# A change to a kernel

A Trainium2 kernel in raw Bass. Each change is traced through the code before it is run; then its result is given, and at the end why.

## The inputs

From the reference program:

~~~python
D_MODEL = 1024
BATCH = 1
SEQ = 1024
DEPTH = 1
MEM_LEN = 256
EPS = 1e-6
D_MIX = D_MODEL
D_CONV = D_MIX // 2
CONV_HEADS = 8
CONV_WIDTH = 31
D_SSM = D_MIX - D_CONV
SSM_GROUP = 16
N_SSM_GROUPS = D_SSM // SSM_GROUP
SSM_STATE = 64
N_XHEADS = 4
XHEAD_DIM = D_MODEL // N_XHEADS
N_EXPERT_GROUPS = 4
EXPERTS_PER_GROUP = 8
N_EXPERTS = N_EXPERT_GROUPS * EXPERTS_PER_GROUP
TOP_K = 2
D_EXPERT = D_MODEL // 2
MOE_BLOCK = 128
kernel_name = "hymba_conformer_s5_hmoe_block"
~~~

The reference program's inputs, by name, type and shape:

~~~text
x: float32 [1, 1024, 1024]
mem: float32 [1, 256, 1024]
norm_mix_w: float32 [1, 1024]
w_in: float32 [1, 1024, 1536]
conv_w: float32 [1, 31, 512]
conv_b: float32 [1, 512]
conv_ln_w: float32 [1, 512]
conv_ln_b: float32 [1, 512]
ssm_A_re: float32 [1, 32, 64]
ssm_A_im: float32 [1, 32, 64]
ssm_log_dt: float32 [1, 32]
ssm_B_re: float32 [1, 32, 64, 16]
ssm_B_im: float32 [1, 32, 64, 16]
ssm_C_re: float32 [1, 32, 16, 64]
ssm_C_im: float32 [1, 32, 16, 64]
ssm_D: float32 [1, 32, 16]
ssm_glu_w: float32 [1, 32, 16, 32]
w_out: float32 [1, 1024, 1024]
norm_x_w: float32 [1, 1024]
norm_mem_w: float32 [1, 1024]
xq_w: float32 [1, 1024, 1024]
xk_w: float32 [1, 1024, 1024]
xv_w: float32 [1, 1024, 1024]
xo_w: float32 [1, 1024, 1024]
norm_ffn_w: float32 [1, 1024]
router_group_w: float32 [1, 1024, 4]
router_group_b: float32 [1, 4]
router_expert_w: float32 [1, 1024, 32]
router_expert_b: float32 [1, 4, 8]
moe_w1: float32 [1, 32, 1024, 512]
moe_w3: float32 [1, 32, 1024, 512]
moe_w2: float32 [1, 32, 512, 1024]
final_norm_w: float32 [1024]
~~~

## The kernel

This version passes the check below. Parts that the changes do not touch are left out, as marked.

~~~python
from contextlib import ExitStack
import numpy as np
import concourse.bass as bass
from concourse import mybir
F32 = mybir.dt.float32
F32R = mybir.dt.float32r
I32 = mybir.dt.int32
ALU = mybir.AluOpType
ACT = mybir.ActivationFunctionType
AX = mybir.AxisListType
P = 128
KB = 1024
# ... lines 13 to 22 left out
def hymba_layer(nc, x, mem, norm_mix_w, w_in, conv_w, conv_b, conv_ln_w, conv_ln_b,
# ... lines 24 to 27 left out
    _, S, D = x.shape
    M = mem.shape[1]
    TAPS, DC = conv_w.shape[1:]
    G, NS, CH = B_re.shape[1:]
    NG = router_group_w.shape[2]
    NE = router_expert_w.shape[2]
    EPG = NE // NG
    F = moe_w1.shape[3]
    EPS = 1e-6
    NT = S // P
    KD = D // P
    KC = DC // P
# ... lines 40 to 42 left out
    HD = D // NH
# ... lines 44 to 46 left out
    Q4 = KC
    GQ = P // CH
    PQ = GQ // 2
# ... lines 50 to 56 stand in the diff
    xn_rows = nc.dram_tensor("xn_rows", (S, D), F32, kind="Internal").ap()
    y_rows = nc.dram_tensor("y_rows", (2 * S, D), F32, kind="Internal").ap()
    base = (nc.sbuf_base + 63) // 64 * 64
    def sb(name, kb, shape, dt=F32):
        return nc.alloc_sbuf_tensor_at(name, shape, dt, offset=base + int(kb * KB))
    slab = [sb(f"slab{i}", 16 * i, [P, KD, BANK]) for i in range(3)]
    h = sb("h", 48, [P, NT, D])
# ... lines 64 to 70 left out
    mem_rows = sb("mem_rows", 68, [P, MT, D])
    xT = sb("xT", 80, [P, KD, S])
# ... lines 73 to 76 left out
    conv_acc = yT[:, KC:KD, :]
    c_raw = sb("c_raw", 112, [CH, 2, G * NS])
    PAD = TAPS - 1
    conv_in = sb("conv_in", 128, [P, KC, S + PAD])
    squares = sb("squares", 128, [P, 2, KC, BANK])
    u_perm = sb("u_perm", 144.5, [P, Q4, T, NC])
    b_raw = sb("b_raw", 144.5, [P, 2, NP, CH])
    rows_raw = sb("rows_raw", 146.5, [P, P])
# ... lines 85 to 91 stand in the diff
    phase = [sb("phase0", 172.5, [P, 2, PQ, NC]), sb("phase1", 44, [P, 2, PQ, NC])]
    bpow = sb("bpow", 176.5, [P, 2, PQ, P])
    kern = sb("kern", 180.5, [P, GQ, CH])
# ... lines 95 to 100 left out
    at = [195.25]
    def small(name, shape, dt=F32):
        n = int(np.prod(shape[1:])) * 4
        t = sb(name, at[0], shape, dt)
        at[0] += (n + 31) // 32 * 32 / KB
        assert base + at[0] * KB <= nc.sbuf_usable_end, (name, at[0])
# ... lines 107 to 109 left out
    par = small("par", [P, 5 * KD + 4 * KC])
# ... lines 111 to 117 left out
    stat = small("stat", [P, 3, NT])
# ... lines 119 to 132 left out
    xs = [sb("xs0", 40, [P, D]), sb("xs1", 88, [P, D])]
# ... lines 134 to 146 left out
    at[0] = 160.5
    def late(name, shape, dt=F32):
        n = int(np.prod(shape[1:])) * 4
        t = sb(name, at[0], shape, dt)
        at[0] += (n + 31) // 32 * 32 / KB
        assert at[0] <= 195.25, name
# ... lines 153 to 155 left out
    iota_n = late("iota_n", [P, P])
    assign_no = late("assign_no", [P, 2, NT])
# ... lines 158 to 166 left out
    rank = late("rank", [P, NT, NE])
    over = late("over", [P, NE, 7])
# ... lines 169 to 179 stand in the diff
    rows_of_block = late("rows_of_block", [P, 2, NB], I32)
    meta = late("meta", [P, MAXOV + 1], I32)
    gidx = [late(f"gidx{i}", [P, 1], I32) for i in range(2)]
    sidx = [late(f"sidx{i}", [P, 1], I32) for i in range(2)]
    fin_w = sb("fin_w", 203.25, [P, D])
    NRAW, NSPLIT = 6, 4
    HALF = KD // 2
    raw = [sb(f"raw{i}", 8 * i, [P, HALF, F]) for i in range(NRAW)]
    SPLIT_AT = (128, 144, 96, 112)
    w_hi = [sb(f"w_hi{i}", at_kb, [P, HALF, F], F32R) for i, at_kb in enumerate(SPLIT_AT)]
    w_lo = [sb(f"w_lo{i}", at_kb + 8, [P, HALF, F], F32R) for i, at_kb in enumerate(SPLIT_AT)]
    xg = [sb(f"xg{i}", 80 + 4 * i, [P, D]) for i in range(2)]
# ... lines 192 to 196 left out
    hid_hi = sb("hid_hi", 180, [P, KF, P], F32R)
    hid_lo = sb("hid_lo", 182, [P, KF, P], F32R)
# ... lines 199 to 206 stand in the diff
    bank_full = [sem(f"bank_full{i}") for i in range(8)]
    bank_free = [sem(f"bank_free{i}") for i in range(8)]
    bank_uses = [0] * 8
    use_of = {}
    consts_ready = sem("consts_ready")
    pool_step = sem("pool_step")
# ... lines 213 to 218 stand in the diff
    x_in = [sem(f"x_in{t}") for t in range(NT)]
    mem_in = sem("mem_in")
# ... lines 221 to 267 left out
    xn_out = [sem("xn_out0"), sem("xn_out1")]
# ... lines 269 to 273 left out
    sel_ready = sem("sel_ready")
    sel_used = sem("sel_used")
    class Norm:
        def __init__(self, name, *more):
            self.squares, self.var, self.root, self.rstd = (
                sem(f"{name}_{x}") for x in ("squares", "var", "root", "rstd"))
            if "scaled" in more:
                self.scaled = sem(f"{name}_scaled")
            if "stored" in more:
                self.stored = sem(f"{name}_stored")
    nx, nf = (Norm(n, "scaled", "stored") for n in ("nx", "nf"))
    nm, n1 = (Norm(n, "scaled") for n in ("nm", "n1"))
    n2 = Norm("n2")
    raw_in = [sem(f"raw_in{i}") for i in range(6)]
    hi_ready = sem("hi_ready")
    lo_ready = sem("lo_ready")
    piece_used = sem("piece_used")
    xg_in = [sem("xg_in0"), sem("xg_in1")]
    y_sent = [sem("y_sent0"), sem("y_sent1")]
    gidx_ready = sem("gidx_ready")
    sidx_ready = sem("sidx_ready")
    xg_turned = sem("xg_turned")
# ... lines 296 to 306 left out
    xg_clear = sem("xg_clear")
    rows_moved = sem("rows_moved")
    y_in = [sem(f"y_in{i}") for i in range(NY)]
    comb = sem("comb")
    out_ready = sem("out_ready")
    out_stored = [sem("out_stored0"), sem("out_stored1")]
    def full(eng, key):
        b, n = use_of[key]
        eng.wait_ge(bank_full[b], n)
        return bank[b]
    def wait_for(eng, s, n):
        if not (isinstance(n, int) and n <= 0):
            eng.wait_ge(s, n)
    def linker(eng, step):
        count = [0]
        def link(ins):
            count[0] += 1
            ins.then_inc(step, 1)
            eng.wait_ge(step, count[0])
# ... lines 326 to 328 left out
    slabs = [(w_in[0], 0, 0, None), (w_in[0], BANK, 1, None), (w_in[0], 2 * BANK, 2, None),
             (xk_w[0], 0, 0, ("g", KC - 1, 1)), (xk_w[0], BANK, 1, ("g", KC - 1, 1)),
# ... lines 331 to 340 left out
    with nc.Block() as block:
        @block.tensor
        def _(pe):
            def take(*banks):
                for b in banks:
                    if bank_uses[b]:
                        pe.wait_ge(bank_free[b], bank_uses[b])
            def give(b, ins, key):
                bank_uses[b] += 1
                use_of[key] = (b, bank_uses[b])
                ins.then_inc(bank_full[b], 1)
# ... lines 352 to 358 stand in the diff
                pe.wait_ge(norm.scaled, t + 1)
                take(*banks)
                for c in range(KD):
                    last = turn(bank[banks[c // 4]][:, (c % 4) * P:(c % 4 + 1) * P], src[:, c * P:(c + 1) * P])
                    if c == 3:
                        give(banks[0], last, (key, t, 0))
                bank_uses[banks[1]] += 1
# ... lines 366 to 372 stand in the diff
            give(2, last, "a_raw")
            pe.wait_ge(late_params_in, 16 * 3)
            for ri in range(2):
                for p in range(NP):
# ... lines 377 to 387 stand in the diff
                            last = nc.tensor.matmul(bank[b][:], slab[w][:, k, i * P:(i + 1) * P],
                                                    xT[:, k, half * BANK:(half + 1) * BANK],
# ... lines 390 to 392 left out
            for i in range(KC):
                for half in range(2):
                    b = 4 + half
                    take(b)
                    for k in range(KD):
                        last = nc.tensor.matmul(bank[b][:], slab[2][:, k, i * P:(i + 1) * P],
                                                xT[:, k, half * BANK:(half + 1) * BANK],
                                                start=(k == 0), stop=(k == KD - 1))
                    give(b, last, ("u", i, half))
            for t in range(MT):
                turn_rows(nm, mem_rows[:, t, :], t, (6, 7), "m")
            def setup(q):
# ... lines 405 to 410 left out
                for g2 in range(2):
                    take(g2)
                    rows = slice(g2 * NS, (g2 + 1) * NS)
# ... lines 414 to 439 left out
            def chunk_outputs(q):
# ... lines 441 to 444 left out
                for p in PAIRS:
# ... lines 446 to 448 left out
                    for ri in range(2):
                        for g2 in range(2):
                            rows = slice(g2 * NS, (g2 + 1) * NS)
# ... lines 452 to 479 left out
            def channel_means(src, ready, key):
                for half in range(2):
                    pe.wait_ge(ready, half + 1 if ready is not conv_done else KC)
# ... lines 483 to 525 left out
            pe.wait_ge(yconv_ready, KC)
# ... lines 527 to 556 left out
            for s in range(NT + 2):
# ... lines 558 to 588 left out
                if 0 <= t:
                    pe.wait_ge(nf.stored, t + 1)
# ... lines 591 to 609 left out
            give(1, nc.tensor.matmul(bank[1][:, 0:NT * NE], ones[:], mask, start=True, stop=True), "total")
            take(2)
            pe.wait_ge(sel_ready, 1)
# ... lines 613 to 615 left out
            last.then_inc(sel_used, 1)
            bank_uses[2] += 1
            take(*range(8))
            def turn_tokens(b, n, i):
                pe.wait_ge(xg_in[b], 16 * n)
# ... lines 621 to 623 left out
                last.then_inc(xg_turned, 1)
            def piece_ready(j, k):
                pe.wait_ge(hi_ready, 12 * j + k + 1)
                pe.wait_ge(lo_ready, 12 * j + k + 1)
                return w_hi[k % NSPLIT], w_lo[k % NSPLIT]
            def up(j, k, b, out, half):
# ... lines 630 to 634 left out
                last.then_inc(piece_used, 1)
# ... lines 636 to 640 left out
            def down(j, k, i):
# ... lines 642 to 644 left out
                for part in range(2):
# ... lines 646 to 653 left out
                    last.then_inc(piece_used, 1)
# ... lines 655 to 666 left out
            def next_block(j, s, final=False):
                i, b, k = 2 * j + 1 + s, 1 - s, 4 + 6 * s
                tokens_ready(i)
                up(j, k, b, bank[2][:], 0)
                turn_hidden(i - 1)
                up(j, k + 1, b, bank[2][:], 1)
                down(j, k + 2, i - 1)
                if not final:
                    turn_tokens(s, j + 2, i + 1)
                up(j, k + 4, b, bank[3][:], 0)
                up(j, k + 5, b, bank[3][:], 1)
# ... lines 678 to 682 left out
            for s in range(2):
                next_block(0, s)
            with pe.Fori(1, NE // 2 - 1) as j:
                for s in range(2):
                    next_block(j, s)
            next_block(NE // 2 - 1, 0, final=True)
            last_down(NE // 2 - 1)
            further = pe.value_load(meta[0:1, MAXOV:MAXOV + 1], min_val=0, max_val=MAXOV)
            with pe.Fori(0, MAXOV // 2) as o:
                with pe.If(2 * o < further):
                    turn_tokens(0, NE // 2 + o + 1, NE + 2 * o)
                    first_block(NE // 2 + o)
                    next_block(NE // 2 + o, 0, final=True)
                    last_down(NE // 2 + o)
        @block.sync
        def _(sp):
            def load_slab(n):
                w, c0, place, after = slabs[n]
                if after:
# ... lines 702 to 713 stand in the diff
            load_slab(3)
            load_slab(4)
# ... lines 716 to 740 left out
            for t in range(NT):
                sp.dma_start(h[:, t, :], x_rows[t]).then_inc(x_in[t], 16)
# ... lines 743 to 753 left out
            def load_half(j, k, weights, e, half):
                for part in (hi_ready, lo_ready):
                    wait_for(sp, part, 12 * j + k - NRAW + 1)
                n = HALF * F
                sp.dma_start(raw[k % NRAW][:].rearrange("p c f -> p (c f)"),
                             weights[bass.ds(e, 1)].rearrange("o (p c) f -> p (o c f)", p=P)
                             [:, half * n:(half + 1) * n]).then_inc(raw_in[k % NRAW], 16)
            def load_first(j, e):
                for k, (w, half) in enumerate(((w1, 0), (w1, 1), (w3, 0), (w3, 1))):
                    load_half(j, k, w, e, half)
            def load_next(j, s, e, before):
                for k, (w, n, half) in enumerate(((w1, e, 0), (w1, e, 1), (w2, before, 0), (w2, before, 1),
# ... lines 766 to 770 left out
            for half in range(2):
                full(sp, ("h2", NT - 1, half))
            load_first(0, 0)
            full(sp, ("h2T", NT - 2, 1))
            sp.wait_ge(xn_out[0], 16 * NT // 2)
            for s in range(2):
                load_next(0, s, 1 + s, s)
            with sp.Fori(1, NE // 2 - 1) as j:
                for s in range(2):
# ... lines 780 to 787 stand in the diff
                    e0, e1 = (sp.value_load(meta[0:1, bass.ds(2 * o + b, 1)], min_val=0, max_val=NE - 1)
                              for b in range(2))
# ... lines 790 to 792 left out
            sp.dma_start(fin_w[:], final_norm_w.partition_broadcast(P)).then_inc(final_w_in, 16)
# ... lines 794 to 800 left out
        def _(pool):
            link = linker(pool, pool_step)
            link(nc.gpsimd.memset(ident[:], 0.0))
# ... lines 804 to 812 stand in the diff
            for g in range(GQ):
                for e in range(2):
# ... lines 815 to 817 left out
            pool.wait_ge(nx.squares, NT)
            nc.gpsimd.memset(conv_in[:, :, 0:PAD], 0.0).then_inc(v_ready, 1)
            pool.wait_ge(nx.scaled, NT)
# ... lines 821 to 852 left out
            def tables(q):
# ... lines 854 to 878 left out
                for k, w in enumerate((1, 2, 4)):
# ... lines 880 to 887 left out
                for k in range(7):
                    w = 1 << k
                    power_up([e[:, ri, :, w:2 * w] for ri in range(2)], [e[:, ri, :, 0:w] for ri in range(2)],
                             [ph[:, ri, k, ps].unsqueeze(2).to_broadcast([P, PQ, w]) for ri in range(2)],
                             False, (PQ, w), phase_ready if k == 6 else None, q + 1)
            for i in range(KC):
                gated(i, 0)
                gated(i, 1)
                if i == 1:
# ... lines 897 to 905 stand in the diff
            nc.gpsimd.memset(ones[:], 1.0).then_inc(route_consts, 1)
            iota = dict(allow_small_or_imprecise_dtypes=True)
            nc.gpsimd.iota(iota_n[:], pattern=[[1, P]], base=0, channel_multiplier=0, **iota).then_inc(route_consts, 1)
# ... lines 909 to 914 stand in the diff
                    .then_inc(lo_ready, 1)
            last_token = pool.to_reg(S - 1)
            last_row = pool.to_reg(2 * S - 1)
            def fetch(b):
                pool.sem_inc(rows_moved, 1)
                nc.gpsimd.indirect_dma_start(
                    out=xg[b][:], out_offset=None, in_=xn_rows,
                    in_offset=bass.IndirectOffsetOnAxis(ap=gidx[b][:, 0:1], axis=0),
                    bounds_check=last_token, oob_is_err=False).then_inc(xg_in[b], 16)
            def send(b, i):
                pool.wait_ge(sidx_ready, i + 1)
                pool.wait_ge(yb_ready, i + 1)
                pool.sem_inc(rows_moved, 1)
                nc.gpsimd.indirect_dma_start(
# ... lines 929 to 938 stand in the diff
            for i in (2, 3):
# ... lines 940 to 991 stand in the diff
                nc.scalar.activation(scratch, src, ACT.Square, accum_out=st[:, 0, t:t + 1])\
                    .then_inc(norm.squares, 1)
# ... lines 994 to 996 left out
            def act_scale(norm, dst, src, t, st):
                act.wait_ge(norm.rstd, t + 1)
                nc.scalar.activation(dst, src, ACT.Copy, scale=st[:, 2, t:t + 1]).then_inc(norm.scaled, 1)
            act.wait_ge(x_in[0], 16)
            act_squares(nx, h[:, 0, :], 0, junk_x[:], stat)
            for t in range(NT):
                if t + 1 < NT:
                    act.wait_ge(x_in[t + 1], 16)
                    act_squares(nx, h[:, t + 1, :], t + 1, junk_x[:], stat)
                act_root(nx, t, stat)
# ... lines 1007 to 1010 left out
            act.wait_ge(nx.scaled, NT)
# ... lines 1012 to 1015 left out
            for i in range(KC):
                for half in range(2):
# ... lines 1018 to 1021 left out
                    nc.scalar.activation(conv_a[:], src[:], ACT.Copy).then_inc(conv_a_ready, 1)
                    act.wait_ge(conv_a_ready, n + 1)
                    nc.scalar.sem_inc(bank_free[half], 1)
# ... lines 1025 to 1027 left out
                    nc.scalar.sem_inc(bank_free[2 + half], 1)
            for q in range(NQ):
                for half in range(2):
                    src = full(act, ("u", q, half))
                    nc.scalar.activation(u_perm[:, q, :, half * NC // 2:(half + 1) * NC // 2],
                                         src[:].rearrange("p (c j) -> p j c", j=T), ACT.Copy).then_inc(u_ready, 1)
                    act.wait_ge(u_ready, 2 * q + half + 1)
                    nc.scalar.sem_inc(bank_free[4 + half], 1)
            for t in range(MT):
                for c in range(KD):
                    src = full(act, ("m", t, c // 4))
                    nc.scalar.activation(memT[:, c, t * P:(t + 1) * P], src[:, (c % 4) * P:(c % 4 + 1) * P], ACT.Copy,
                                         scale=par[:, 16 + c:17 + c]).then_inc(memT_ready, 1)
                    if c % 4 == 3:
                        act.wait_ge(memT_ready, t * KD + c + 1)
                        nc.scalar.sem_inc(bank_free[6 + c // 4], 1)
            def read_out(key, dst, src, ready, count, **how):
                b, _ = use_of[key]
                full(act, key)
                nc.scalar.activation(dst, src(bank[b]), how.pop("func", ACT.Copy), **how).then_inc(ready, 1)
                act.wait_ge(ready, count)
                nc.scalar.sem_inc(bank_free[b], 1)
# ... lines 1050 to 1115 left out
            def high_part(key, dst, ready, **how):
                src = full(act, key)
                nc.scalar.activation(dst, src[:], ACT.Copy, **how).then_inc(ready, 1)
# ... lines 1119 to 1141 left out
            for s in range(NT + 2):
                if s < NT:
# ... lines 1144 to 1146 left out
                    for hd in range(NH):
# ... lines 1148 to 1150 left out
                        if hd % 2:
                            act.wait_ge(exp_done, NH * s + hd + 1)
                            nc.scalar.sem_inc(bank_free[hd // 2], 1)
                if s + 1 < NT:
                    turned_high("h1T", s + 1, hT_hi, hT_hi_ready)
                if s + 2 < NT:
                    act_scale(n1, x1s[:], h[:, s + 2, :], s + 2, stat)
                t = s - 1
                if 0 <= t < NT:
# ... lines 1160 to 1162 left out
                    act_squares(nf, h[:, t, :], t, junk[:], stat)
                    act_root(nf, t, stat)
                    if t >= 2:
                        full(act, ("h2T", t - 2, 1))
                        act.wait_ge(xn_out[t % 2], 16 * (t // 2))
                    act_scale(nf, xs[t % 2][:], h[:, t, :], t, stat)
                    act.wait_ge(nf.scaled, t + 1)
                    act.dma_start(xn_rows[t * P:(t + 1) * P, :], xs[t % 2][:]).then_inc(xn_out[t % 2], 16)
                t = s - 2
                if 0 <= t:
# ... lines 1173 to 1186 stand in the diff
            def gate_of(j, k):
                act.wait_ge(piece_used, 12 * j + k)
                nc.scalar.activation(gate_act[:], bank[2][:], ACT.Silu).then_inc(gate_ready, 1)
            def hidden_high(i):
                act.wait_ge(hid_turned, i + 1)
                nc.scalar.activation(hid_hi[:].rearrange("p f n -> p (f n)"), bank[4][:], ACT.Copy)\
                    .then_inc(hid_hi_ready, 1)
            def rows_out(j, k, b):
                act.wait_ge(piece_used, 12 * j + k)
                wait_for(act, y_sent[b], 16 * j)
# ... lines 1197 to 1204 stand in the diff
                split_high(j, 5)
                tokens_high(1, 2 * j + 1)
                split_high(j, 6)
                split_high(j, 7)
            def next_block(j, s, final=False):
                i, k = 2 * j + 1 + s, 4 + 6 * s
                hidden_high(i - 1)
                split_high(j, k + 4)
                gate_of(j, k + 2)
                split_high(j, k + 5)
                split_high(j, k + 6)
                rows_out(j, k + 4, s)
                split_high(j, k + 7)
                if not final:
                    tokens_high(s, i + 1)
                    split_high(j, k + 8)
                    split_high(j, k + 9)
# ... lines 1222 to 1229 stand in the diff
            with act.Fori(1, NE // 2 - 1) as j:
                for s in range(2):
                    next_block(j, s)
            next_block(NE // 2 - 1, 0, final=True)
            last_down(NE // 2 - 1)
# ... lines 1235 to 1240 stand in the diff
            act.wait_ge(comb, 1)
            act_squares(n2, h[:, 0, :], 0, junk_f[:], stat)
            for t in range(NT):
                if t + 1 < NT:
                    act.wait_ge(comb, t + 2)
                    act_squares(n2, h[:, t + 1, :], t + 1, junk_f[:], stat)
                act_root(n2, t, stat)
        @block.vector
        def _(dve):
            link = linker(dve, dve_step)
            V = nc.vector
            def ts(out, a, s1, s2, op0, op1=ALU.bypass):
                return V.tensor_scalar(out, a, s1, s2, op0, op1)
            def stt(out, a, s, b, op0, op1):
                return V.scalar_tensor_tensor(out=out, in0=a, scalar=s, in1=b, op0=op0, op1=op1)
            def tt(out, a, b, op):
                return V.tensor_tensor(out, a, b, op)
            def frees(key, ins):
                ins.then_inc(bank_free[use_of[key][0]], 1)
            def dve_var(norm, t, st):
                dve.wait_ge(norm.squares, t + 1)
                ts(st[:, 1, t:t + 1], st[:, 0, t:t + 1], 1.0 / D, EPS, ALU.mult, ALU.add).then_inc(norm.var, 1)
            def dve_rstd(norm, t, st):
                dve.wait_ge(norm.root, t + 1)
                V.reciprocal(st[:, 2, t:t + 1], st[:, 1, t:t + 1]).then_inc(norm.rstd, 1)
            def dve_store(norm, key, dst, t, c0):
                for b in range(2):
                    src = full(dve, (key, t, b))
                    w = par[:, c0 + 4 * b:c0 + 4 * b + 4].unsqueeze(2).to_broadcast([P, 4, P])
# ... lines 1270 to 1290 stand in the diff
            full(dve, "a_raw")
            link(V.tensor_copy(t16[:, 0:3], bank[2][:, 0:3 * NP].rearrange("p (i n) -> p i n", n=NP)))
            V.sem_inc(bank_free[2], 1)
            full(dve, "c_raw")
            c_turned = bank[3][:].rearrange("p (r n h) -> p r n h", r=2, n=NP)
            link(V.tensor_copy(ct[:, 0], c_turned[:, 0]))
            link(ts(ct[:, 1], c_turned[:, 1], -1.0, None, ALU.mult))
            V.sem_inc(bank_free[3], 1)
# ... lines 1299 to 1301 left out
            def expm1_poly(out, f):
                link(ts(out, f, 1.0 / 5040, None, ALU.mult))
                for c in (1.0 / 720, 1.0 / 120, 1.0 / 24, 1.0 / 6, 0.5, 1.0):
                    link(stt(out, out, c, f, ALU.add, ALU.mult))
            link(ts(z(3), ldt, LOG2E, ROUND, ALU.mult, ALU.add))
            link(ts(z(3), z(3), ROUND, None, ALU.subtract))
# ... lines 1308 to 1324 left out
            ts(z(4), z(4), -PI_LOW, PI_LOW, ALU.max, ALU.min).then_inc(trig_in, 1)
# ... lines 1326 to 1346 left out
            dve.wait_ge(late_params_in, 16 * 3)
# ... lines 1348 to 1370 left out
            V.sem_inc(setup_ready, 1)
# ... lines 1372 to 1384 left out
            def rotate(q):
# ... lines 1386 to 1394 left out
                V.sem_inc(bank_free[6], 1)
                V.sem_inc(bank_free[7], 1)
# ... lines 1397 to 1414 left out
                V.sem_inc(states_ready, 1)
# ... lines 1416 to 1419 left out
            def gated(q):
                for jh in range(2):
# ... lines 1422 to 1428 left out
                    V.sem_inc(bank_free[use_of[("glu", q, jh, 0)][0]], 1)
# ... lines 1430 to 1432 left out
            for half in range(2):
# ... lines 1434 to 1437 left out
                V.sem_inc(bank_free[use_of[("mean", half)][0]], 1)
# ... lines 1439 to 1441 left out
            for half in range(2):
                src = full(dve, ("lnvar", half))
                ts(ln_var[:, half], src[:], EPS, None, ALU.add).then_inc(ln_v, 1)
                dve.wait_ge(ln_v, half + 1)
                V.sem_inc(bank_free[use_of[("lnvar", half)][0]], 1)
# ... lines 1447 to 1459 left out
            def low_part(key, dst, high, ready, made, counts, scale=None):
# ... lines 1461 to 1469 left out
                V.sem_inc(bank_free[use_of[key][0]], 1)
# ... lines 1471 to 1480 left out
            for t in range(NT):
                dve.wait_ge(x_in[t], 32)
                for half in range(2):
# ... lines 1484 to 1487 left out
                    V.sem_inc(bank_free[use_of[("h1", t, half)][0]], 1)
# ... lines 1489 to 1499 left out
            for s in range(NT + 2):
# ... lines 1501 to 1518 left out
                if 0 <= t < NT:
                    for half in range(2):
# ... lines 1521 to 1524 left out
                        V.sem_inc(bank_free[use_of[("h2", t, half)][0]], 1)
# ... lines 1526 to 1564 left out
            total = bank[1][:, 0:NT * NE].rearrange("p (t e) -> p t e", e=NE)
# ... lines 1566 to 1568 left out
            V.sem_inc(bank_free[1], 1)
            full(dve, "rank")
            link(tt(rank[:], bank[0][:, 0:NT * NE].rearrange("p (t e) -> p t e", e=NE), offs[:, 0:NT], ALU.add))
            V.sem_inc(bank_free[0], 1)
            further, upto_e, shift_e, first_e = ev[:, 0], ev[:, 1], ev[:, 2], ev[:, 3]
# ... lines 1574 to 1578 left out
            link(tt(shift_e, shift_e, iota_n[:, 0:NE], ALU.subtract))
            link(ts(shift_e, shift_e, float(NE - 1), float(P), ALU.add, ALU.mult))
            link(ts(first_e, iota_n[:, 0:NE], float(P), None, ALU.mult))
            link(ts(etmp[:], rank[:], float(P), None, ALU.is_ge))
            link(tt(etmp[:], etmp[:], shift_e.unsqueeze(1).to_broadcast([P, NT, NE]), ALU.mult))
            link(tt(rank[:], rank[:], etmp[:], ALU.add))
            link(tt(rank[:], rank[:], first_e.unsqueeze(1).to_broadcast([P, NT, NE]), ALU.add))
            for k in range(2):
                link(tt(etmp[:], rank[:], pick[:, k], ALU.mult))
                link(V.tensor_reduce(out=posf[:, 0, k], in_=etmp[:], axis=AX.X, op=ALU.add))
            link(V.tensor_copy(posi[:, 0], posf[:, 0]))
            link(ts(posi[:, 1], posi[:, 0], 7, None, ALU.logical_shift_right))
            link(ts(posi[:, 0], posi[:, 0], P - 1, None, ALU.bitwise_and))
            link(V.tensor_copy(posf[:], posi[:]))
            def spread(a, n):
                return a.rearrange("p k t -> p (k t)").unsqueeze(2).to_broadcast([P, 2 * NT, n])
            def count(n):
# ... lines 1596 to 1602 stand in the diff
            link(stt(slotv[:, 1], slots, -1.0, slotv[:, 0], ALU.add, ALU.add))
# ... lines 1604 to 1615 stand in the diff
                dve.wait_ge(xg_in[b], 16 * n)
                copy_rows(0, gidx[b], block, gidx_ready)
            def weigh_tokens(i):
                dve.wait_ge(xg_turned, i + 1)
                for half in range(2):
                    w = par[:, 48 + 4 * half:52 + 4 * half].unsqueeze(2).to_broadcast([P, 4, P])
# ... lines 1622 to 1628 left out
            def split_low(j, k):
                dve.wait_ge(hi_ready, 12 * j + k + 1)
                tt(w_lo[k % NSPLIT][:], raw[k % NRAW][:], w_hi[k % NSPLIT][:].bitcast(F32), ALU.subtract)\
                    .then_inc(lo_ready, 1)
            def gate_up(j, k, i):
                dve.wait_ge(gate_ready, i + 1)
                dve.wait_ge(piece_used, 12 * j + k)
# ... lines 1636 to 1656 left out
            def next_block(j, s, gather=False, final=False):
                i, k = 2 * j + 1 + s, 4 + 6 * s
                hidden_low(i - 1)
                split_low(j, k + 4)
                scatter_rows(j, s)
                split_low(j, k + 5)
                split_low(j, k + 6)
                if gather:
                    next_gather(s, j + 2, i + 3)
                if not final:
                    weigh_tokens(i + 1)
                split_low(j, k + 7)
                if not final:
                    tokens_low(s, i + 1)
                    split_low(j, k + 8)
                gate_up(j, k + 6, i)
                if not final:
                    split_low(j, k + 9)
            def last_down(j):
                hidden_low(2 * j + 1)
# ... lines 1677 to 1702 stand in the diff
            def combine(t):
                dve.wait_ge(y_in[t % NY], 16 * (t // NY + 1))
# ... lines 1705 to 1720 stand in the diff
         "ssm_D", "ssm_glu_w", "w_out", "norm_x_w", "norm_mem_w", "xq_w", "xk_w", "xv_w", "xo_w",
         "norm_ffn_w", "router_group_w", "router_group_b", "router_expert_w", "router_expert_b",
# ... lines 1723 to 1735 left out
~~~

## The check

Each version is built for the chip and then run in the instruction-level simulator with its race detector on. The run must end, and the outputs must be finite and agree with the reference within bounds. A version can fail by a data race, a semaphore race, a deadlock, NaN or inf, wrong values, a read of memory that it has not written, or a refusal by the build. The simulator fills memory that was never written with NaN and refuses most reads of bytes that still belong to an earlier tile. The race detector takes semaphore waits and drains, with what follows from them, as order. Queue order serves between TensorE's matmuls and transposes, except in the row-tile case below; on another engine it does not order a compute instruction's write after an earlier compute instruction's read, whatever the distance. It also counts as data races, when nothing orders them, two engines on one PSUM bank and 32-partition quadrant, reads included; two matmuls from different row tiles of one tiling mode into one bank and quadrant; and two Pool instructions in which different Q7 cores both read or both write the same 16 partitions, the cores being counted from each operand's start partition. A wait on an engine's compute instruction covers its earlier compute instructions. Most reads of SBUF or PSUM bytes last written under another tensor's name are refused, padding included.

## Change 1, to the kernel above

~~~diff
--- before.py
+++ after.py
@@ -50,7 +50,7 @@
     NP = G // 2
     NR = NG + NE
     MAXOV = 2 * S // P
-    NB = NE + MAXOV
+    NB = NE + MAXOV + 2
     assert CH * T == P and 2 * NS == P and NC == P and S == 2 * BANK and D == 2 * BANK
     u_bounce = nc.dram_tensor("u_bounce", (Q4, GQ, CH, T, NC), F32, kind="Internal").ap()
     y_bounce = nc.dram_tensor("y_bounce", (Q4, GQ, CH, T, NC), F32, kind="Internal").ap()
@@ -85,7 +85,7 @@
     taps_raw = sb("taps_raw", 147, [P, P])
     a_raw = sb("a_raw", 147.5, [NP, 3, P])
     dt_raw = sb("dt_raw", 149, [NP, 2])
-    xs0 = [sb(f"xs0_{i}", 150 + 4 * i, [P, D]) for i in range(2)]
+    xs0 = [sb(f"xs0_{i}", at_kb, [P, D]) for i, at_kb in enumerate((150, 154, 164.5, 168.5))]
     lift = [sb("lift0", 160.5, [P, 2, PQ, P]), sb("lift1", 32, [P, 2, PQ, P])]
     toep = [sb("toep0", 164.5, [P, GQ, P]), sb("toep1", 36, [P, GQ, P])]
     readout = [sb("readout0", 168.5, [P, 2, PQ, P]), sb("readout1", 40, [P, 2, PQ, P])]
@@ -169,11 +169,12 @@
     ev = late("ev", [P, 5, NE])
     posi = late("posi", [P, 2, 2, NT], I32)
     posf = late("posf", [P, 2, 2, NT])
-    row_of = sb("row_of", 88, [P, 2 * NT, P])
-    block_of = sb("block_of", 188, [P, 2 * NT, NB])
+    row_of = sb("row_of", 88, [P, 2 * NT, P], F32R)
+    block_of = sb("block_of", 188, [P, 2 * NT, NB], F32R)
     slotv = late("slotv", [P, 2, NB])
     ovcmp = late("ovcmp", [P, MAXOV, NE])
     ovf = late("ovf", [P, MAXOV + 1])
+    print("LATE", at[0])
     assert at[0] <= 188
     at[0] = 192
     gates = late("gates", [P, NT, 2])
@@ -199,8 +200,8 @@
     yb = [sb("yb0", 184, [P, D]), sb("yb1", 92, [P, D])]
     NY = 4
     ytile = [sb(f"ytile{i}", 80 + 8 * i, [P, 2, D]) for i in range(NY)]
-    otile = [sb(f"otile{i}", 112 + 4 * i, [P, D]) for i in range(2)]
-    junk_f = sb("junk_f", 120, [P, D])
+    otile = [sb(f"otile{i}", 112 + 4 * i, [P, D]) for i in range(4)]
+    junk_f = sb("junk_f", 128, [P, D])
     bank = [nc.alloc_psum_tensor(f"bank{i}", [P, BANK], F32) for i in range(8)]
     def sem(name):
         return nc.alloc_semaphore(name)
@@ -213,6 +214,7 @@
     dve_step = sem("dve_step")
     act_step = sem("act_step")
     params_in = sem("params_in")
+    poles_in = sem("poles_in")
     late_params_in = sem("late_params_in")
     braw_in = sem("braw_in")
     glu_in = sem("glu_in")
@@ -352,7 +354,7 @@
             def turn(out, src, n=P):
                 return nc.tensor.transpose(out, src, ident[0:n, 0:n])
             pe.wait_ge(consts_ready, 1)
-            pe.wait_ge(params_in, 16 * 12)
+            pe.wait_ge(params_in, 16 * 9)
             give(0, turn(bank[0][:, 0:48], rows_raw[0:48, :], 48), "par")
             give(1, turn(bank[1][:, 0:TAPS * KC], taps_raw[0:TAPS * KC, :], TAPS * KC), "taps")
             def turn_rows(norm, src, t, banks, key):
@@ -366,7 +368,8 @@
                 use_of[(key, t, 1)] = (banks[1], bank_uses[banks[1]])
                 last.then_inc(bank_full[banks[1]], 1)
             for t in range(NT):
-                turn_rows(nx, xs0[t % 2], t, (4, 5) if t % 2 else (6, 7), "x")
+                turn_rows(nx, xs0[t % 4], t, (4, 5) if t % 2 else (6, 7), "x")
+            pe.wait_ge(poles_in, 16 * 3)
             pe.wait_ge(consts_ready, 3)
             for i in range(3):
                 last = turn(bank[2][:, i * NP:(i + 1) * NP], a_raw[:, i, :], NP)
@@ -377,11 +380,12 @@
                     o = (ri * NP + p) * CH
                     last = turn(bank[3][:, o:o + CH], c_raw[:, ri, p * P:(p + 1) * P], CH)
             give(3, last, "c_raw")
-            pe.wait_ge(nx.stored, NT)
             for n in range(2):
                 slab_loaded(pe, n)
             for i in range(KC):
                 for half in range(2):
+                    if i == 0:
+                        pe.wait_ge(nx.stored, (half + 1) * NT // 2)
                     for w, b in ((0, half), (1, 2 + half)):
                         take(b)
                         for k in range(KD):
@@ -702,12 +706,18 @@
                     full(sp, after)
                 sp.dma_start(slab[place][:], col_major(w, c0, BANK)).then_inc(slab_in[place], 16)
             x_rows = x[0].rearrange("(t p) d -> t p d", p=P)
-            for t in range(4):
+            for t in range(NT):
                 sp.dma_start(h[:, t, :], x_rows[t]).then_inc(x_in[t], 16)
+            sp.dma_start(a_raw[:, 0, :], A_re[0].rearrange("(n g) p -> n (g p)", g=2)).then_inc(poles_in, 16)
+            sp.dma_start(a_raw[:, 1, :], A_im[0].rearrange("(n g) p -> n (g p)", g=2)).then_inc(poles_in, 16)
+            sp.dma_start(dt_raw[:], log_dt[0].rearrange("(n g) -> n g", g=2)).then_inc(poles_in, 16)
             load_slab(0)
-            for t in range(4, NT):
-                sp.dma_start(h[:, t, :], x_rows[t]).then_inc(x_in[t], 16)
             load_slab(1)
+            sp.dma_start(c_raw[:, 0, :].rearrange("h (g p) -> h g p", p=NS),
+                         C_re[0].rearrange("g h p -> h g p")).then_inc(late_params_in, 16)
+            sp.dma_start(c_raw[:, 1, :].rearrange("h (g p) -> h g p", p=NS),
+                         C_im[0].rearrange("g h p -> h g p")).then_inc(late_params_in, 16)
+            sp.dma_start(par[:, 48:56], norm_ffn_w[0].rearrange("(p c) -> p c", p=P)).then_inc(late_params_in, 16)
             load_slab(2)
             sp.wait_ge(nx.scaled, 7)
             sp.dma_start(mem_rows[:], mem[0].rearrange("(t p) d -> p t d", p=P)).then_inc(mem_in, 16)
@@ -780,8 +790,7 @@
                     load_next(j, s, 2 * j + 1 + s, 2 * j + s)
             load_next(NE // 2 - 1, 0, NE - 1, NE - 2)
             load_last(NE // 2 - 1, NE - 1)
-            full(sp, "total")
-            sp.wait_ge(gidx_ready, 1)
+            sp.wait_ge(gidx_ready, 3)
             further = sp.value_load(meta[0:1, MAXOV:MAXOV + 1], min_val=0, max_val=MAXOV)
             with sp.Fori(0, MAXOV // 2) as o:
                 with sp.If(2 * o < further):
@@ -804,9 +813,16 @@
             nc.gpsimd.affine_select(out=ident[:], in_=ident[:], compare_op=ALU.not_equal, fill=1.0, base=0,
                                     pattern=[[-1, P]], channel_multiplier=1).then_inc(consts_ready, 1)
             nc.gpsimd.memset(means[:], 1.0 / DC).then_inc(consts_ready, 1)
+            for w, r in ((norm_mix_w, 0), (norm_x_w, 8), (norm_mem_w, 16), (norm_ffn_w, 24)):
+                pool.dma_start(rows_raw[r:r + KD, :], w[0].rearrange("(c p) -> c p", p=P)).then_inc(params_in, 16)
+            for i, w in enumerate((conv_b, conv_ln_w, conv_ln_b, ssm_D.rearrange("a g c -> a (g c)"))):
+                pool.dma_start(rows_raw[32 + 4 * i:36 + 4 * i, :],
+                               w[0].rearrange("(c p) -> c p", p=P)).then_inc(params_in, 16)
+            pool.dma_start(taps_raw[0:TAPS * KC, :], conv_w[0].rearrange("k (c p) -> (k c) p", p=P))\
+                .then_inc(params_in, 16)
             for ri, b in enumerate((B_re, B_im)):
                 pool.dma_start(b_raw[:, ri], b[0].rearrange("(n g) p h -> (g p) n h", g=2)).then_inc(braw_in, 16)
-            pool.wait_ge(params_in, 16 * 12)
+            pool.wait_ge(poles_in, 16 * 3)
             nc.gpsimd.tensor_copy(a_raw[:, 2, :].rearrange("n (g p) -> n g p", g=2),
                                   dt_raw[:].unsqueeze(2).to_broadcast([NP, 2, NS])).then_inc(consts_ready, 1)
             link(nc.gpsimd.memset(glu_lhs[:], 0.0))
@@ -897,9 +913,7 @@
                     tables(0)
             for q in range(1, NQ):
                 tables(q)
-            full(pool, ("router", NT - 1))
-            for b in range(2):
-                pool.wait_ge(xn_out[b], 16 * NT // 2)
+            full(pool, ("s", NT - 1, 1))
             link(nc.gpsimd.memset(upper[:], 1.0))
             nc.gpsimd.affine_select(out=upper[:], in_=upper[:], compare_op=ALU.is_gt, fill=0.0, base=0,
                                     pattern=[[1, P]], channel_multiplier=-1).then_inc(route_consts, 1)
@@ -909,6 +923,8 @@
             nc.gpsimd.iota(assign_no[:], pattern=[[1, 2], [2 * P, NT]], base=1, channel_multiplier=2, **iota)\
                 .then_inc(route_consts, 1)
             nc.gpsimd.iota(limits[:], pattern=[[P, 7]], base=P, channel_multiplier=0, **iota).then_inc(route_consts, 1)
+            for b in range(2):
+                nc.gpsimd.memset(xg[b][:], 0.0).then_inc(xg_clear, 1)
             for k in range(NSPLIT):
                 pool.wait_ge(hi_ready, k + 1)
                 nc.gpsimd.tensor_tensor(out=w_lo[k][:], in0=raw[k][:], in1=w_hi[k][:].bitcast(F32), op=ALU.subtract)\
@@ -929,10 +945,9 @@
                     out=y_rows, out_offset=bass.IndirectOffsetOnAxis(ap=sidx[b][:, 0:1], axis=0),
                     in_=yb[b][:], in_offset=None,
                     bounds_check=last_row, oob_is_err=False).then_inc(y_sent[b], 16)
-            pool.wait_ge(sel_used, 1)
+            pool.wait_ge(xg_clear, 2)
             for b in range(2):
-                nc.gpsimd.memset(xg[b][:], 0.0).then_inc(xg_clear, 1)
-            pool.wait_ge(xg_clear, 2)
+                pool.wait_ge(xn_out[b], 16 * NT // 2)
             for b in range(2):
                 pool.wait_ge(gidx_ready, b + 1)
                 fetch(b)
@@ -940,52 +955,39 @@
                 pool.wait_ge(gidx_ready, i + 1)
                 pool.wait_ge(xg_turned, i - 1)
                 fetch(i % 2)
-            with pool.Fori(0, NE // 2 - 2) as j:
+            with pool.Fori(0, NE // 2 - 1) as j:
                 for b in range(2):
                     send(b, 2 * j + b)
                     pool.wait_ge(gidx_ready, 2 * j + b + 5)
                     pool.wait_ge(xg_turned, 2 * j + b + 3)
                     fetch(b)
-            for i in range(NE - 4, NE):
+            for i in range(NE - 2, NE):
                 send(i % 2, i)
             further = pool.value_load(meta[0:1, MAXOV:MAXOV + 1], min_val=0, max_val=MAXOV)
             with pool.Fori(0, MAXOV // 2) as o:
                 with pool.If(2 * o < further):
                     for b in range(2):
-                        pool.wait_ge(gidx_ready, NE + 2 * o + b + 1)
+                        pool.wait_ge(gidx_ready, NE + 2 * o + b + 3)
+                        pool.wait_ge(xg_turned, NE + 2 * o + b + 1)
                         fetch(b)
                     for b in range(2):
                         send(b, NE + 2 * o + b)
                     for b in range(2):
                         pool.wait_ge(y_sent[b], 16 * (NE // 2 + 1) + 16 * o)
+                        pool.wait_ge(xg_in[b], 16 * (NE // 2 + 2) + 16 * o)
             for b in range(2):
                 pool.wait_ge(y_sent[b], 16 * (NE // 2))
+                pool.wait_ge(xg_in[b], 16 * (NE // 2 + 1))
             nc.gpsimd.memset(pool_mark[:], 0.0).then_inc(over_done, 1)
             out_rows = out[0].rearrange("(t p) d -> t p d", p=P)
             for t in range(NT):
                 pool.wait_ge(out_ready, t + 1)
-                pool.dma_start(out_rows[t], otile[t % 2][:]).then_inc(out_stored[t % 2], 16)
+                pool.dma_start(out_rows[t], otile[t % 4][:]).then_inc(out_stored[t % 2], 16)
             for b in range(2):
                 pool.wait_ge(out_stored[b], 16 * NT // 2)
         @block.scalar
         def _(act):
             link = linker(act, act_step)
-            rows = ((norm_mix_w, 0), (norm_x_w, 8), (norm_mem_w, 16), (norm_ffn_w, 24))
-            for w, r in rows:
-                act.dma_start(rows_raw[r:r + KD, :], w[0].rearrange("(c p) -> c p", p=P)).then_inc(params_in, 16)
-            for i, w in enumerate((conv_b, conv_ln_w, conv_ln_b, ssm_D.rearrange("a g c -> a (g c)"))):
-                act.dma_start(rows_raw[32 + 4 * i:36 + 4 * i, :],
-                               w[0].rearrange("(c p) -> c p", p=P)).then_inc(params_in, 16)
-            act.dma_start(taps_raw[0:TAPS * KC, :], conv_w[0].rearrange("k (c p) -> (k c) p", p=P))\
-                .then_inc(params_in, 16)
-            act.dma_start(a_raw[:, 0, :], A_re[0].rearrange("(n g) p -> n (g p)", g=2)).then_inc(params_in, 16)
-            act.dma_start(a_raw[:, 1, :], A_im[0].rearrange("(n g) p -> n (g p)", g=2)).then_inc(params_in, 16)
-            act.dma_start(dt_raw[:], log_dt[0].rearrange("(n g) -> n g", g=2)).then_inc(params_in, 16)
-            act.dma_start(c_raw[:, 0, :].rearrange("h (g p) -> h g p", p=NS),
-                           C_re[0].rearrange("g h p -> h g p")).then_inc(late_params_in, 16)
-            act.dma_start(c_raw[:, 1, :].rearrange("h (g p) -> h g p", p=NS),
-                           C_im[0].rearrange("g h p -> h g p")).then_inc(late_params_in, 16)
-            act.dma_start(par[:, 48:56], norm_ffn_w[0].rearrange("(p c) -> p c", p=P)).then_inc(late_params_in, 16)
             def act_squares(norm, src, t, scratch, st):
                 if t > 0:
                     act.wait_ge(norm.squares, t)
@@ -1173,14 +1175,20 @@
                     read_out(("router", t), logits[:, t, :], lambda b: b[:, 0:NR], logit_ready, t + 1)
                 if s < NT:
                     turned_high("pT", s, pT_hi, pT_hi_ready)
+            def split_high(j, k):
+                act.wait_ge(raw_in[k % NRAW], 16 * (2 * j + k // NRAW + 1))
+                wait_for(act, piece_used, 12 * j + k - NSPLIT + 1)
+                nc.scalar.activation(w_hi[k % NSPLIT][:], raw[k % NRAW][:], ACT.Copy).then_inc(hi_ready, 1)
+            for half in range(2):
+                full(act, ("h2", NT - 1, half))
+            for k in range(2):
+                split_high(0, k)
             act.wait_ge(rexp_in, 1)
             nc.scalar.activation(gsel[:, 0], gsel[:, 0], ACT.Exp).then_inc(rexp_out, 1)
             act.wait_ge(rexp_in, 2)
             nc.scalar.activation(col[:, 6], col[:, 6], ACT.Exp).then_inc(rexp_out, 1)
-            def split_high(j, k):
-                act.wait_ge(raw_in[k % NRAW], 16 * (2 * j + k // NRAW + 1))
-                wait_for(act, piece_used, 12 * j + k - NSPLIT + 1)
-                nc.scalar.activation(w_hi[k % NSPLIT][:], raw[k % NRAW][:], ACT.Copy).then_inc(hi_ready, 1)
+            for k in range(2, NSPLIT):
+                split_high(0, k)
             def tokens_high(b, i):
                 act.wait_ge(xw_ready, i + 1)
                 nc.scalar.activation(x_hi[b][:], xw[:], ACT.Copy).then_inc(x_hi_ready, 1)
@@ -1197,8 +1205,6 @@
                 nc.scalar.activation(yb[b][:, 0:BANK], bank[5][:], ACT.Copy)
                 nc.scalar.activation(yb[b][:, BANK:D], bank[6][:], ACT.Copy).then_inc(yb_ready, 1)
             def first_block(j):
-                for k in range(NSPLIT):
-                    split_high(j, k)
                 tokens_high(0, 2 * j)
                 split_high(j, 4)
                 gate_of(j, 2)
@@ -1222,8 +1228,6 @@
             def last_down(j):
                 hidden_high(2 * j + 1)
                 rows_out(j, 12, 1)
-            for half in range(2):
-                full(act, ("h2", NT - 1, half))
             first_block(0)
             for s in range(2):
                 next_block(0, s)
@@ -1235,6 +1239,8 @@
             further = act.value_load(meta[0:1, MAXOV:MAXOV + 1], min_val=0, max_val=MAXOV)
             with act.Fori(0, MAXOV // 2) as o:
                 with act.If(2 * o < further):
+                    for k in range(NSPLIT):
+                        split_high(NE // 2 + o, k)
                     first_block(NE // 2 + o)
                     next_block(NE // 2 + o, 0, final=True)
                     last_down(NE // 2 + o)
@@ -1270,21 +1276,23 @@
                     link(tt(dst[:, 4 * b:4 * b + 4], src[:].rearrange("p (c n) -> p c n", n=P), w, ALU.mult))
                     V.sem_inc(bank_free[use_of[(key, t, b)][0]], 1)
                 V.sem_inc(norm.stored, 1)
-            full(dve, "par")
-            link(V.tensor_copy(par[:, 0:48], bank[0][:, 0:48]))
-            V.sem_inc(bank_free[0], 1)
             dve_var(nx, 0, stat)
-            for t in range(NT + 1):
-                if t < NT:
-                    if t + 1 < NT:
-                        dve_var(nx, t + 1, stat)
-                    dve_rstd(nx, t, stat)
-                    dve.wait_ge(nx.rstd, t + 1)
-                    if t >= 2:
-                        full(dve, ("x", t - 2, 1))
-                    ts(xs0[t % 2][:], h[:, t, :], stat[:, 2, t:t + 1], None, ALU.mult).then_inc(nx.scaled, 1)
-                if t > 0:
-                    dve_store(nx, "x", xT[:, :, (t - 1) * P:t * P], t - 1, 0)
+            for s in range(NT + 3):
+                if s < NT:
+                    if s + 1 < NT:
+                        dve_var(nx, s + 1, stat)
+                    dve_rstd(nx, s, stat)
+                    dve.wait_ge(nx.rstd, s + 1)
+                    if s >= 4:
+                        full(dve, ("x", s - 4, 1))
+                    ts(xs0[s % 4][:], h[:, s, :], stat[:, 2, s:s + 1], None, ALU.mult).then_inc(nx.scaled, 1)
+                t = s - 3
+                if t == 0:
+                    full(dve, "par")
+                    link(V.tensor_copy(par[:, 0:48], bank[0][:, 0:48]))
+                    V.sem_inc(bank_free[0], 1)
+                if t >= 0:
+                    dve_store(nx, "x", xT[:, :, t * P:(t + 1) * P], t, 0)
             full(dve, "taps")
             link(V.tensor_copy(taps[:], bank[1][:, 0:TAPS * KC]))
             V.sem_inc(bank_free[1], 1)
@@ -1596,7 +1604,7 @@
                 return iota_n[:, 0:n].unsqueeze(1).to_broadcast([P, 2 * NT, n])
             tt(row_of[:], count(P), spread(posf[:, 0], P), ALU.is_equal)
             link(tt(block_of[:], count(NB), spread(posf[:, 1], NB), ALU.is_equal))
-            tt(block_of[:], block_of[:], spread(assign_no[:], NB), ALU.mult).then_inc(sel_ready, 1)
+            tt(block_of[:], block_of[:].bitcast(F32), spread(assign_no[:], NB), ALU.mult).then_inc(sel_ready, 1)
             dve.wait_ge(sel_used, 1)
             slots = bank[2][:, 0:NB]
             link(ts(slotv[:, 0], slots, 0.0, float(NO_ROW), ALU.is_equal, ALU.mult))
@@ -1604,12 +1612,6 @@
             V.sem_inc(bank_free[2], 1)
             link(V.tensor_copy(rows_of_block[:, 1], slotv[:, 1]))
             link(ts(rows_of_block[:, 0], rows_of_block[:, 1], 1, None, ALU.logical_shift_right))
-            link(tt(ovcmp[:], iota_n[:, 0:MAXOV].unsqueeze(2).to_broadcast([P, MAXOV, NE]),
-                    upto_e.unsqueeze(1).to_broadcast([P, MAXOV, NE]), ALU.is_ge))
-            link(V.tensor_reduce(out=ovf[:, 0:MAXOV], in_=ovcmp[:], axis=AX.X, op=ALU.add))
-            link(ts(ovf[:, 0:MAXOV], ovf[:, 0:MAXOV], float(NE - 1), None, ALU.min))
-            link(V.tensor_copy(ovf[:, MAXOV:MAXOV + 1], ev[:, 1, NE - 1:NE]))
-            link(V.tensor_copy(meta[:], ovf[:]))
             def copy_rows(which, dst, block, ready):
                 V.tensor_copy(dst[:], rows_of_block[:, which, bass.ds(block, 1)]).then_inc(ready, 1)
             def next_gather(b, n, block):
@@ -1677,26 +1679,30 @@
                 scatter_rows(j, 1)
             copy_rows(0, gidx[0], 0, gidx_ready)
             copy_rows(0, gidx[1], 1, gidx_ready)
+            link(tt(ovcmp[:], iota_n[:, 0:MAXOV].unsqueeze(2).to_broadcast([P, MAXOV, NE]),
+                    upto_e.unsqueeze(1).to_broadcast([P, MAXOV, NE]), ALU.is_ge))
+            link(V.tensor_reduce(out=ovf[:, 0:MAXOV], in_=ovcmp[:], axis=AX.X, op=ALU.add))
+            link(ts(ovf[:, 0:MAXOV], ovf[:, 0:MAXOV], float(NE - 1), None, ALU.min))
+            link(V.tensor_copy(ovf[:, MAXOV:MAXOV + 1], ev[:, 1, NE - 1:NE]))
+            link(V.tensor_copy(meta[:], ovf[:]))
             next_gather(0, 1, 2)
             first_block(0, gather=True)
             for s in range(2):
                 next_block(0, s, gather=True)
-            with dve.Fori(1, NE // 2 - 2) as j:
+            with dve.Fori(1, NE // 2 - 1) as j:
                 for s in range(2):
                     next_block(j, s, gather=True)
-            for s in range(2):
-                next_block(NE // 2 - 2, s)
             next_block(NE // 2 - 1, 0, final=True)
             last_down(NE // 2 - 1)
             count = dve.value_load(meta[0:1, MAXOV:MAXOV + 1], min_val=0, max_val=MAXOV)
             with dve.Fori(0, MAXOV // 2) as o:
                 with dve.If(2 * o < count):
                     j = NE // 2 + o
-                    for b in range(2):
-                        next_gather(b, j, 2 * j + b)
                     for k in range(NSPLIT):
                         split_low(j, k)
                     first_block(j)
+                    for b in range(2):
+                        next_gather(b, j + 1, 2 * j + 2 + b)
                     next_block(j, 0, final=True)
                     last_down(j)
             dve.wait_ge(final_w_in, 16)
@@ -1705,16 +1711,17 @@
                 link(stt(h[:, t, :], ytile[t % NY][:, 0], gates[:, t, 0:1], h[:, t, :], ALU.mult, ALU.add))
                 stt(h[:, t, :], ytile[t % NY][:, 1], gates[:, t, 1:2], h[:, t, :], ALU.mult, ALU.add).then_inc(comb, 1)
             combine(0)
+            combine(1)
             for t in range(NT):
-                if t + 1 < NT:
-                    combine(t + 1)
+                if t + 2 < NT:
+                    combine(t + 2)
                 dve_var(n2, t, stat)
                 dve_rstd(n2, t, stat)
                 dve.wait_ge(n2.rstd, t + 1)
                 dve.wait_ge(comb, t + 1)
-                if t >= 2:
-                    dve.wait_ge(out_stored[t % 2], 16 * (t // 2))
-                stt(otile[t % 2][:], h[:, t, :], stat[:, 2, t:t + 1], fin_w[:], ALU.mult, ALU.mult)\
+                if t >= 4:
+                    dve.wait_ge(out_stored[t % 2], 16 * (t // 2 - 1))
+                stt(otile[t % 4][:], h[:, t, :], stat[:, 2, t:t + 1], fin_w[:], ALU.mult, ALU.mult)\
                     .then_inc(out_ready, 1)
 NAMES = ["x", "mem", "norm_mix_w", "w_in", "conv_w", "conv_b", "conv_ln_w", "conv_ln_b",
          "ssm_A_re", "ssm_A_im", "ssm_log_dt", "ssm_B_re", "ssm_B_im", "ssm_C_re", "ssm_C_im",
~~~

### Trace

1. Hunks, in order.
   - NB goes from 48 to 50.
   - `xs0` grows from two to four buffers, at 150, 154, 164.5 and 168.5 KB.
   - `row_of` and `block_of` become F32R. A host `print` is added.
   - `otile` grows to four at 112..128, and `junk_f` moves to 128.
   - `poles_in` is new. PE waits `params_in` 16*9 and `poles_in` 16*3.
   - The x turns use `xs0[t % 4]`, and the `nx.stored` wait is split by half.
   - SP loads all x rows, then poles, slabs and the late parameters. Pool loads the rows and taps.
   - Pool's routing constants wait for `("s", NT - 1, 1)`. The `xg` memsets move up and the `xn_out` waits move down.
   - Gathers are prefetched two blocks past expert 31, and the overflow loop is shifted.
   - ACT splits four pieces before `first_block`.
   - DVE's x loop is staggered by three. The `meta` computation moves after the first two gathers.
   - The tail combines two tiles ahead, with four `otile` buffers and an unchanged pair of `out_stored` semaphores.

2. Space. `block_of` is 16*50*4 = 3200 B, so 188 + 3.125 = 191.125 KB, below the 192 where `gates` starts. `slotv` and `rows_of_block` are 400 B each, padded to 416, which is 32 B more than before. Some neighbouring declarations are left out; asserts guard the limits.

3. F32R operands. `block_of[:].bitcast(F32)` is read and F32R is written, the form already used for `w_hi`. `row_of` holds 0 or 1. `assign_no` reaches 1 + 1 + 2*127 + 256*7 = 2048, so at most 11 significant bits. The selecting matmul's lines are left out, and the Trainium skill does not say how many bits F32R keeps. No fault is visible here.

4. Parameter semaphores. Pool issues 4 + 4 + 1 = 9 DMAs on `params_in`, and PE waits 144, the full total. SP issues three on `poles_in`; Pool and PE wait 48. `late_params_in` still totals 48. Each wait is for a whole total, so partial completions cannot meet it. `rows_raw[0:48]` and 124 tap rows are covered before the turns.

5. x loop. Can it deadlock? DVE scales s=0..3 with no bank wait. At s=3 it frees `par` and stores t=0, freeing banks 6 and 7 for PE's t=2. At s=4 it waits for `("x", 0, 1)`, which PE reaches from scaled 1. At s=7 it waits for `("x", 3, 1)`, whose banks were freed by the store of t=1 at s=4. The loop progresses to s=10. `xs0[s % 4]` is rewritten only after PE's turn of s-4. PE's half 0 waits `nx.stored` 4, covering columns 0:512, and half 1 waits 8. Both match the slices read.

6. `xs0_2` and `xs0_3` share bytes with `toep0` and `readout0`. PE finishes the x turns before `"a_raw"`, which DVE waits for before the SSM setup. The table writers' own lines are left out.

7. Earlier Pool constants and `xg` memsets. What lived at 80 to 88 KB and in the late region during attention is among the omitted lines, so the printed code shows no conflict. `fetch` itself still follows `pool.wait_ge(xg_clear, 2)`, `pool.wait_ge(xn_out[b], 16 * NT // 2)` and `gidx_ready`.

8. ACT's early splits. ACT's loop ends with `read_out(("router", t), ...)` for t=7, so PE has finished the router matmuls before `split_high(0, 0)`. Pieces 2 and 3 still follow both `rexp_in` waits. Pool's splits wait `hi_ready`, and DVE's routing does not wait on them; there is no cycle.

9. `meta`. DVE increments `gidx_ready` twice, links the five `meta` steps, and then `next_gather(0, 1, 2)` raises it to 3. SP's `sp.wait_ge(gidx_ready, 3)` therefore covers the write. PE waits `lo_ready` beyond 4, which DVE raises later; Pool waits `gidx_ready` 5 and more.

10. Gather pipeline. DVE publishes blocks 0..3 around its first block (the `first_block` body is omitted), then 2j+4+s. At j=14 these are 32 and 33, giving `gidx_ready` 34. Pool at j=14, b=1 waits 34 and `xg_turned` 32, which PE's `next_block(14, 1)` supplies by turning token block 31. Each `xg_in` then totals 17*16 = 272.
    - At overflow o=0 PE waits 16*17, and DVE publishes 34 and 35. Pool waits 35 and 36 with `xg_turned` 33 and 34, then fetches.
    - At o=7 the last block is 2*23 + 2 + 1 = 49, inside NB = 50.
    - With no overflow, Pool waits `xg_in` 272 before `over_done`, so the prefetch has landed before `xg` bytes become `ytile`.

11. Tail memory. `otile[2]` and `otile[3]` at 120 to 128 cover `w_lo[3]`, and `junk_f` at 128 covers `w_hi[0]`. ACT's last `rows_out` waits on `piece_used`, and DVE's `y_in` wait follows the final sends, which depend on those matmuls. That reuse is ordered.

12. Tail semaphores. Pool issues `pool.dma_start(out_rows[t], otile[t % 4][:]).then_inc(out_stored[t % 2], 16)` after only `out_ready` t+1. Tiles 0, 2, 4, 6 share `out_stored[0]`; 1, 3, 5, 7 share `out_stored[1]`.
    - Formerly DVE at t=2 waited 16 before writing tile 2, so store 2 could not start until store 0 had landed. One store per semaphore was in flight.
    - Now t=0..3 are written with no such wait. `out_ready` reaches 3 and Pool can issue store 2 while store 0 is running.
    - At t=4 DVE runs `dve.wait_ge(out_stored[0], 16 * (4 // 2 - 1))`, a wait for 16, before overwriting `otile[0]`, which store 0 reads.

13. Can that 16 come from anything but store 0? The Trainium skill's page on DMA says each of the 16 engines posts its own +1 as its share lands, and that two in-flight DMAs sharing one semaphore can satisfy a wait before the first has landed. So 10 increments from store 0 and 6 from store 2 reach 16. Does another line order the two? Between the stores Pool has only the `out_ready` waits, and DVE raises 3 without reading `out_stored`. Nothing closes it. The same holds at t=5 on `out_stored[1]` and at t=6 with stores 2 and 4 (wait 32). Pool's final waits of 64 ask for totals and are sound.

14. Weighing. The gathers, x loop, parameter loads and `meta` close on printed lines; the early memsets rest on omitted addresses and stay a smaller risk. The demonstrated fault is the `out_stored` wait for 16, which increments of two unordered stores can meet. The overwrite of `otile[0]` under store 0 is its consequence, but the ambiguous wait itself comes first. Expected result: a semaphore race in the output tail.

Verdict before the run: it fails with a semaphore race (chance of passing: 8 in 100).

### Result

The version failed with a data race.

~~~text
RaceCondition: Single-core race (core 0)
WRITE(row_of_154) without proper synchronization with prior op READ(xs1_123) that updates xn_out1 to 64, but this WRITE only waited on xn_out1 >= 48. The prior op is SDMA packets on HWDGE queue of Activation (qActDynamicHW) engines 0,1,2,3,4,5,6,7,8,9,10,11,12,13,14,15 (#11 on engine 0).
Prior Instruction I-5741 : ACT DMACopy wait:S[nf_scaled]>=8 out=[dt.float32@xn_rows_set+917504:[[1024, 128], [1, 1024]]] in=[dt.float32@xs1_123_set:[[1024, 128], [1, 1024]]] queue=qActDynamicHW mode=Copy oob_is_err=True cce_op=AluOpType.bypass single_packet=False ant_dge_precooked=True  update:S[xn_out1]+=16
Current Instruction I-7736 : DVE TensorTensor wait:S[dve_step]>=353 out=[dt.float32r@row_of_154_set:[[2048, 128], [1, 2048]]] in=[dt.float32@iota_n_138_set:[[128, 128], [0, 16], [1, 128]], dt.float32@posf_153_set:[[32, 128], [1, 16], [0, 128]]] op=AluOpType.is_equal 
~~~

## Trying a fix

The message sets ACT's store of `xs1` (read; `xn_out1` to 64) against DVE's write of `row_of`. Both start at 88 KB. Offset 917504 is row 896, so t=7; the 48 is ACT's own earlier wait, `16 * (t // 2)`. Before the change Pool waited for all `xn_out` ahead of `route_consts`, likely carrying that order to DVE. Moving the wait below the constants removed it; `fetch` stays covered, `row_of` does not. DVE needs the full 64 directly before its write, which keeps Pool's early constants. Trace steps 12 and 13 also hold: two unordered stores share each `out_stored` semaphore, so 16 need not mean store 0. Pool must see a pair's earlier store land before issuing the next, which needs no further semaphore.

~~~diff
--- before.py
+++ after.py
@@ -983,4 +983,6 @@
             for t in range(NT):
                 pool.wait_ge(out_ready, t + 1)
+                if t >= 2:
+                    pool.wait_ge(out_stored[t % 2], 16 * (t // 2))
                 pool.dma_start(out_rows[t], otile[t % 4][:]).then_inc(out_stored[t % 2], 16)
             for b in range(2):
@@ -1603,4 +1605,5 @@
             def count(n):
                 return iota_n[:, 0:n].unsqueeze(1).to_broadcast([P, 2 * NT, n])
+            dve.wait_ge(xn_out[1], 16 * NT // 2)
             tt(row_of[:], count(P), spread(posf[:, 0], P), ALU.is_equal)
             link(tt(block_of[:], count(NB), spread(posf[:, 1], NB), ALU.is_equal))
~~~

Four stores of 16 give the awaited 64, and ACT issues them without needing `row_of`, so no cycle arises. In the tail Pool waits 16 before store 2 and 32 before store 4; each later increment then follows those that DVE's wait counted, and all four `otile` buffers stay in use. No semaphore or space is added. The main risk is a hidden race over left-out addresses after the stopping point, in the prefetch or overflow path; a pass is likelier. Chance of passing: 82 in 100.

The patched version failed with a semaphore race.

~~~text
SemaphoreRace: DVE (I-7778) increments semaphore 226:lo_ready from 4 to 5 and is not ordered after SP (I-3815)'s wait for it >= 2, which can be met by Pool (I-4693) (incremented it to 2) and also by this update: on hardware the wait may pass after either.
~~~

### A second try, on top of the first

The first fault is gone, since DVE runs past `row_of`; another that it hid now shows. SP's wait for `lo_ready` >= 2 is piece 7 in `load_half` (0 + 7 - 6 + 1). Pool's split of piece 1 raised it to 2, and DVE's first split, piece 4, raises it to 5. Before the change the `xg` memsets followed Pool's splits, so `pool.wait_ge(xg_clear, 2)` covered the splits before `fetch`. Moved ahead of them, the memsets say nothing of the splits, and issuing a gather after them is not their completion. Pool must wait for `lo_ready` 4 before fetching. DVE reaches its split only after `next_gather(0, 1, 2)` waits for `xg_in`, so its increments then follow all of Pool's. The memsets stay early.

~~~diff
--- before.py
+++ after.py
@@ -947,4 +947,5 @@
                     bounds_check=last_row, oob_is_err=False).then_inc(y_sent[b], 16)
             pool.wait_ge(xg_clear, 2)
+            pool.wait_ge(lo_ready, NSPLIT)
             for b in range(2):
                 pool.wait_ge(xn_out[b], 16 * NT // 2)
~~~

The wait counts Pool's own four increments; DVE's fifth follows a gather issued after it, so SP's and PE's small counts are no longer ambiguous. ACT's four pieces do not depend on a fetch, so there is no cycle, and no semaphore is added. What remains is the unexercised rest: the gather prefetch, the overflow loop and the tail with its ordered stores, whose printed counts agree. A further hidden race over left-out lines is possible but less likely than a pass. Chance of passing: 80 in 100.

The patched version passed the check.

The run confirms that the added waits remove both reported races; the patched version was not run on a chip. They cure the faults by real order. The first fetch gives up its overlap with Pool's splits, as before the change; the tail gives up two stores in flight per `out_stored` semaphore, and no run tested that hunk alone. "directly before its write" is too strict: a DVE wait for the full 64 may stand earlier, as long as it follows all DVE work that ACT's stores need, and an inherited one would serve too. The two uses of "Pool must" are too strict as well: a semaphore for each `otile` buffer, if two more could be had, would order its reuse, and a DVE wait for `lo_ready` 4 before its first split would order the increments; neither was run. That this first split is piece 4 is read from the message's count, because the body of DVE's `first_block` is left out.

## Why change 1 failed

The deciding rule is the checker's: queue order between TensorE's matmuls and transposes apart, order comes from semaphore waits and drains and what follows from them, and a moved wait takes its order along. The `row_of` write reads `iota_n`, a routing constant that Pool formerly made after the full `xn_out` wait, so DVE followed that wait through the constants. The line of DVE's own wait is not printed, but the kernel before the change passed, so its read of `iota_n` was ordered after Pool's write.

The second fault has a rule for semaphores: an increment that a wait did not count, but that could help to meet it in place of one it counted, is safe only when ordered after that wait or after the increments it counted. DVE's was ordered after neither. A wait on an engine's compute instruction covers its earlier compute instructions, so the memsets protected the splits only while they came later.

A chip can be harmed: the Trainium skill's DMA page says only the full completion count shows the transfer finished, so late rows of `xn_rows` could take `row_of` values. How often is not run.

The trace in hindsight. Step 7 went wrong at "so the printed code shows no conflict"; what it says of `fetch` and its `xn_out` waits holds. It asked only whether the moved `xn_out` waits still guarded the gather, and assumed they guarded nothing else. The moved wait's other beneficiary, `row_of` at 88 over `xs1` at 88, was printed; step 3 treated `row_of` only as a dtype change.

For Pool's splits, step 8 checked only for a cycle, and step 7 counted `pool.wait_ge(xg_clear, 2)` as kept without asking what else it had covered. The run after the first try showed that loss as a semaphore race on `lo_ready`.

Steps 12 and 13 on `out_stored` hold as reasoning but no run showed that fault: the checker stopped earlier both times, and the first try had already ordered the stores. The patched version does not have it.

Step 14 therefore put first a later fault that no run reached, and its expected semaphore race was the wrong kind for this change: the run gave a data race. A semaphore race came only after the first try, and on another semaphore.

To carry over. When a wait moves later on one engine, list all that it used to order, on other engines too. For a DMA's completion these include the later writers of the source's bytes and the later readers and writers of the destination's. Check that each still waits for the full count or inherits it. When an instruction whose completion is waited for moves earlier, list what that wait used to cover.
